# A change to a kernel

A Trainium2 kernel in raw Bass. Each change is traced through the code before it is run; then its result is given, and at the end why.

## The inputs

From the reference program:

~~~python
D_MODEL = 1024
BATCH = 1
SEQ = 512
DEPTH = 1
PLE_DIM = 256
M_HEADS = 4
M_HEAD_DIM = 128
M_WIDTH = M_HEADS * M_HEAD_DIM
M_CONV = 4
M_CHUNK = 64
DA_HEADS = 4
DA_HEAD_DIM = 64
DA_V_DIM = 2 * DA_HEAD_DIM
DA_QK_WIDTH = DA_HEADS * 2 * DA_HEAD_DIM
DA_WIDTH = DA_HEADS * DA_V_DIM
Q_BLOCK = 128
REL_BUCKETS = 32
REL_MAX_DIST = 128
D_FF = 2816
FFN_CONV = 3
N_BRANCHES = 2
EPS = 1e-6
NEG_BIG = -1e30
SPLITS = (M_WIDTH, M_WIDTH, M_WIDTH, M_WIDTH, M_HEADS, M_HEADS,
          DA_QK_WIDTH, DA_QK_WIDTH, DA_WIDTH, N_BRANCHES * D_MODEL)
IN_COLS = sum(SPLITS)
_first_inputs = first_inputs
DEPTH_2 = 2
N_MIXERS = 3
BLOCK = 128
NORM_EPS = 1e-6
SB_HEADS = 16
SB_HEAD_DIM = 64
SB_WIDTH = SB_HEADS * SB_HEAD_DIM
MLA_HEADS = 8
MLA_NOPE_DIM = 128
MLA_ROPE_DIM = 64
MLA_QK_DIM = MLA_NOPE_DIM + MLA_ROPE_DIM
MLA_V_DIM = 128
MLA_Q_RANK = 256
MLA_KV_RANK = 128
MLA_WIDTH = MLA_HEADS * MLA_V_DIM
ROPE_THETA = 10000.0
SWA_HEADS = 16
SWA_KV_HEADS = 4
SWA_HEAD_DIM = 64
H_A = 8
def setup_inputs(seed=0):
    out = dict(first_inputs(seed))
    for name, value in second_inputs(seed + 1).items():
        if name != "x":
            out[name + "_2"] = value
    for name, value in third_inputs(seed + 2).items():
        if name != "x":
            out[name + "_3"] = value
    return out
def setup_inputs(seed=0):
    import zlib
    import numpy as np
    out = dict(_drawn_inputs(seed))
    spreads = {}
    factors = {'m_conv_b': 7.518,
     'norm_ple_g': 8.0,
     'l0_norm_2': 8.0,
     'l1_norm_2': 8.0,
     'l1_q_a_norm_2': 8.0,
     'l1_kv_a_norm_2': 8.0,
     'l1_q_head_norm_2': 8.0,
     'l1_k_head_norm_2': 8.0,
     'norm_post_g_3': 23.424,
     'b_ada_3': 8.0,
     'norm_pre_g_3': 8.0,
     'sgu_ln_g_3': 6.527,
     'sgu_ln_b_3': 6.444,
     'sgu_b_3': 6.519,
     'fox_b_f_3': 3.939,
     'gnorm_a_g_3': 5.737,
     'gnorm_b_g_3': 5.94}
    for name, (base, spread) in spreads.items():
        noise = np.random.default_rng([zlib.crc32(name.encode()), seed]).standard_normal(out[name].shape)
        drawn = base * np.exp(spread * noise) if base else spread * noise
        out[name] = __import__('jax').numpy.asarray(drawn.astype(out[name].dtype))
    for name, factor in factors.items():
        out[name] = (out[name] * factor).astype(out[name].dtype)
    return out
~~~

## The kernel

This version passes the check below. Parts that the changes do not touch are left out, as marked.

~~~python
from contextlib import ExitStack
import numpy as np
import concourse.bass as bass
from concourse import mybir
F32 = mybir.dt.float32
F32R = mybir.dt.float32r
ALU = mybir.AluOpType
ACT = mybir.ActivationFunctionType
AX = mybir.AxisListType
P = 128
S = 512
D = 1024
DT = D // P
NQ = S // P
# ... lines 15 to 18 left out
M_HEADS, M_W, M_CONV = 4, 512, 4
DA_HEADS, DA_W, DA_D = 4, 512, 64
# ... lines 21 to 24 left out
MLA_HEADS, MLA_ROPE = 8, 64
# ... lines 26 to 28 left out
EPS = 1e-6
NEG = -1e30
NREL = P + S
BLK = [S - P * i for i in range(NQ)]
OFF = [0, 512, 896, 1152]
ZOFF = [0, 512, 1024, 896]
STRIPS = sum(BLK)
NADA = 36
PCOLS = dict(
# ... lines 38 to 40 left out
    eps=1, eps2=1, eps_da=1, rel=4)
CCOLS = dict(ident=128, ones=128, tri=128, nots=128, neg=128, flip=128, causal=128, trig=512)
NCONR = 768
def offsets(cols):
    at, out = 0, {}
# ... lines 46 to 50 left out
COFF, NCON = offsets(CCOLS)
G_IF, G_OG, G_VM, G_MQK = 0, 1, 3, 5
G_VD, G_DQK = 9, 11
# ... lines 54 to 60 left out
G_FFN2 = G_OUT3 + 4
G_FF = G_FFN2 + 3 * CH
G_U, G_VG, G_FV, G_FQK, G_OUT4 = (G_FF + 1, G_FF + 4), G_FF + 2, G_FF + 5, G_FF + 7, G_FF + 11
FOX_TILES = FOX_HEADS * NQ
# ... lines 65 to 70 stand in the diff
ARENA_N = 17472
def build(nc, x_in, p_in, par_in, con_in, hot_in, rows_in, sguw_in, w_in, ada_in, rel_tmp, out, stage):
    with ExitStack() as ctx:
        def sb(name, shape, dt=F32):
            return ctx.enter_context(nc.sbuf_tensor(name, shape, dt))
        sems = {}
        def sem(name):
            if name not in sems:
                sems[name] = ctx.enter_context(nc.semaphore(name))
            return sems[name]
        X = sb("X", [P, DT, S])
        HH = sb("HH", [P, DT, S], F32R)
        HL = sb("HL", [P, DT, S], F32R)
        YH = sb("YH", [P, DT, S], F32R)
        YL = sb("YL", [P, DT, S], F32R)
# ... lines 86 to 89 left out
        CON = sb("CON", [P, NCON])
# ... lines 91 to 94 left out
        COLS = sb("COLS", [P, 64])
        SHIFT = sb("SHIFT", [P, 48], F32R)
        ARENA = sb("ARENA", [P, ARENA_N])
        PS = ctx.enter_context(nc.psum_tensor("PS", [P, 8, S], F32))
        PSF = PS[:, :, :].rearrange("p b n -> p (b n)")
        def par(name, i=0, rows=slice(0, P)):
            return PAR[rows, bass.ds(POFF[name] + i, 1)]
        def con(name):
            return CON[:, COFF[name]:COFF[name] + CCOLS[name]]
        IDENT, ONES, CAUSAL, NEGM = (con(n) for n in ("ident", "ones", "causal", "neg"))
# ... lines 105 to 107 left out
        LAT = 5
        def pick(h, k):
            return CON[0:k, COFF["ident"] + h:COFF["ident"] + h + 1].to_broadcast([k, P])
        class Carve:
            def __init__(self, at=0):
                self.at = at
            def __call__(self, n):
                piece = ARENA[:, self.at:self.at + n]
                self.at += n
                assert self.at <= ARENA_N, self.at
                return piece
            def tiles(self, k, n=S):
                return self(k * n).rearrange("p (k n) -> p k n", k=k)
        a = Carve(ARENA_N - 10 * S)
        ACC2, FIRST, SQ, ACC1, NT, NRS = a(S), a(S), a.tiles(3), a(S), a.tiles(3), a(S)
# ... lines 123 to 136 stand in the diff
        a = Carve()
        CV, GE, GT = a.tiles(4), a.tiles(2), a.tiles(2)
        ada_at = a.at
        a = Carve(ada_at + 3 * 2048)
        PIN = a.tiles(2)
        a = Carve(14 * S)
        ADA = [a(2048) for _ in range(3)]
        CROW = a(D)
        CROWP = PSF[:, 4 * S:4 * S + D]
        ACC = ARENA[:, ada_at:ada_at + DT * S].rearrange("p (k n) -> p k n", k=DT)
# ... lines 147 to 161 left out
        LNB, SGW, SGB = a.tiles(2), a(1024).rearrange("p (h i) -> p h i", h=8), a(512).rearrange("p (q i) -> p q i", q=4)
# ... lines 163 to 169 left out
        def psb(b, rows=slice(0, P)):
            return PS[rows, b, :]
        @block.sync
        def _(sp):
# ... lines 174 to 177 left out
            sp.dma_start(CON[:, :], con_in).then_inc(sem("con_dma"), 16)
            sp.dma_start(WT[1][:, :], w_in[1]).then_inc(sem("w_dma1"), 16)
            def panel(g, s):
                sp.wait_ge(sem("w_lo"), g - 1)
                sp.dma_start(WT[s][:, :], w_in[bass.ds(g, 1)].rearrange("a p n -> (a p) n")).then_inc(sem(f"w_dma{s}"), 16)
# ... lines 183 to 200 left out
            def ada(aidx, s, first=False):
                if not first:
                    sp.wait_ge(sem("ada_used"), aidx - 2)
                sp.dma_start(ADA[s], ada_in[bass.ds(aidx, 1)].rearrange("a p n -> (a p) n")).then_inc(sem(f"ada_dma{s}"), 16)
# ... lines 205 to 222 left out
        def _(pool):
            def low(g, s, width=PANEL):
                pool.wait_ge(sem("w_hi"), g + 1)
                for c in range(0, width, PANEL // 4):
                    e = slice(c, c + PANEL // 4)
# ... lines 228 to 230 left out
            with pool.Fori(0, (n_panels - 1) // 2) as i:
                low(2 * i + 1, 1)
                low(2 * i + 2, 0)
            if n_panels % 2 == 0:
# ... lines 235 to 246 stand in the diff
            def take():
                t = tiles[0]
                tiles[0] += 1
                b = t % 2
                if t >= 2:
                    pe.wait_ge(sem(f"a_free{b}"), t // 2)
                return b
            def exact3(o, w, r, first, last):
                i0 = nc.tensor.matmul(o, w[0], r[0], start=first, stop=False, skip_group_check=True)
                nc.tensor.matmul(o, w[0], r[1], start=False, stop=False, skip_group_check=True)
                i2 = nc.tensor.matmul(o, w[1], r[0], start=False, stop=last, skip_group_check=True)
                return i0, i2
            def wtile(s, kt, ncol, k, c0, c1, base=0):
                w = lambda t: t[s][:, base + k * ncol + c0:base + k * ncol + c1]
                return w(WH), w(WL)
            def used(g, i0):
                if not (isinstance(g, int) and g == 0):
                    i0.then_inc(sem("w_used"), 1)
            def feature_tiles(g, s, kt, ncol, rh, rl, cols, base=0, first_of_panel=True, bank=None, done="a_done"):
                for j, c in enumerate(cols):
                    b = take() if bank is None else bank(j)
                    for k in range(kt):
                        if kt == DT:
                            h_tile(k)
                        i0, i2 = exact3(psb(b), wtile(s, kt, ncol, k, c, c + P, base), (rh(k), rl(k)), k == 0, k == kt - 1)
                        if first_of_panel and j == 0 and k == 0:
                            used(g, i0)
                    i2.then_inc(sem(done), 1)
            def token_tiles(g, s, kt, ncol, width, nt):
                per = S // width
                for t0 in range(0, NQ, per):
                    for c in range(0, ncol, width):
                        b = take()
                        for q in range(per):
                            tok = slice(P * (t0 + q), P * (t0 + q + 1))
                            for k in range(kt):
                                h_tile(k)
                                i0, i2 = exact3(PS[:, b, q * width:(q + 1) * width], (nt[0][:, k, tok], nt[1][:, k, tok]),
# ... lines 285 to 287 left out
                        i2.then_inc(sem("a_done"), 1)
            h_hi, h_lo = (lambda k: HH[:, k, :]), (lambda k: HL[:, k, :])
            y_hi, y_lo = (lambda k: YH[:, k, :]), (lambda k: YL[:, k, :])
            def square(k):
                pe.wait_ge(sem("sq_ready"), n["sq"] + k + 1)
# ... lines 293 to 311 left out
            def raw_tile(g, c, b, src=(HH, HL), ncol=256, opens=False, sums=None, last=False, shift=None):
# ... lines 313 to 320 left out
                for k in range(DT):
                    h_tile(k)
                    w = wtile(s, DT, ncol, k, c, c + P)
                    i0 = nc.tensor.matmul(psb(b), w[0], src[0][:, k, :], start=k == 0, stop=False, skip_group_check=True)
                    i1 = nc.tensor.matmul(psb(b), w[0], src[1][:, k, :], start=False, stop=False, skip_group_check=True)
                    i2 = nc.tensor.matmul(psb(b), w[1], src[0][:, k, :], start=False, stop=k == DT - 1, skip_group_check=True)
# ... lines 327 to 330 left out
                    if sums == "tiles":
# ... lines 332 to 334 left out
                i2.then_inc(sem("a_done"), 1)
# ... lines 336 to 345 left out
            def panel_h(g):
                open_panel(g)
                feature_tiles(g, g % 2, 8, 256, h_hi, h_lo, (0, P))
            def v_panel(g):
                open_panel(g)
                token_tiles(g, g % 2, 8, 256, 256, (HH, HL))
            def out_gemm(g0, src, ready):
                for g in range(g0, g0 + 4):
                    open_panel(g)
                    for c in (0, P):
                        b = take()
                        for k in range(DT):
                            if g == g0 and c == 0:
                                pe.wait_ge(sem(ready), k + 1)
                            i0, i2 = exact3(psb(b), wtile(g % 2, 8, 256, k, c, c + P), (src[0][:, k, :], src[1][:, k, :]), k == 0, k == DT - 1)
                            if c == 0 and k == 0:
                                used(g, i0)
                        i2.then_inc(sem("a_done"), 1)
            fresh_h()
            open_panel(G_IF)
# ... lines 366 to 368 left out
            panel_h(G_OG + 1)
            for g in (G_VM, G_VM + 1):
                v_panel(g)
            pe.wait_ge(sem("hot_dma"), 16)
# ... lines 373 to 426 stand in the diff
                h, i = (v + 1) // NQ + 1, (v + 1) % NQ
                if h >= DA_HEADS:
                    return
                g = G_DQK + h
                for step in range(DA_STEPS[i], DA_STEPS[i + 1]):
                    c, k = divmod(step, DT)
                    if step == 0:
                        open_panel(g)
                    if k == 0:
                        dq["b"] = take()
                    i0, i2 = exact3(psb(dq["b"]), wtile(g % 2, 8, 256, k, P * c, P * c + P), (h_hi(k), h_lo(k)), k == 0, k == DT - 1)
                    if step == 0:
                        used(g, i0)
                    if k == DT - 1:
                        i2.then_inc(sem("a_done"), 1)
            def da_score(v):
# ... lines 443 to 447 left out
                for c in range(2):
                    r = slice(64 * c, 64 * c + 64)
                    m = nc.tensor.matmul(PS[:, b + c, 0:w], QB_[r, h % 2, P * j:w], KB_[r, h % 2, 0:w], start=True, stop=False,
                                         skip_group_check=True)
                pe.wait_ge(sem("dbias_ready"), h + 1)
                o = 512 * (h % 2) + 384 - P * j
                for c in range(2):
                    for part in (LBH, LBL):
                        m = nc.tensor.matmul(PS[:, b + c, 0:w], FLIP_R, part[:, o:o + w], start=False, stop=part is LBL,
                                             skip_group_check=True)
# ... lines 458 to 468 left out
            def da_squares(h):
                b = take()
                pe.wait_ge(sem("dsq_ready"), h + 1)
                nc.tensor.matmul(psb(b), ONES, SQB_, start=True, stop=True).then_inc(sem("a_done"), 1)
# ... lines 473 to 527 left out
                        i2.then_inc(sem("a_done"), 1)
# ... lines 529 to 607 left out
                    i2.then_inc(sem("a_done"), 1)
# ... lines 609 to 625 left out
                m.then_inc(sem("a_done"), 1)
# ... lines 627 to 637 left out
                        i2.then_inc(sem("a_done"), 1)
# ... lines 639 to 655 left out
                m.then_inc(sem("a_done"), 1)
# ... lines 657 to 662 left out
                m.then_inc(sem("a_done"), 1)
# ... lines 664 to 722 left out
            raw_tile(G_FF, 0, take(), ncol=P, opens=True, sums="tiles", shift=(1, SHIFT_BANKS[0]))
# ... lines 724 to 742 left out
                m.then_inc(sem("a_done"), 1)
            fq = dict(b=0)
            def fox_panel(v):
# ... lines 746 to 749 left out
                for step in range(FOX_STEPS[i], FOX_STEPS[i + 1]):
# ... lines 751 to 755 left out
                    i0, i2 = exact3(psb(fq["b"]), wtile(g % 2, 8, 256, k, P * c, P * c + P), (h_hi(k), h_lo(k)), k == 0, k == DT - 1)
# ... lines 757 to 759 left out
                        i2.then_inc(sem("a_done"), 1)
# ... lines 761 to 792 left out
            for v in range(FOX_TILES):
# ... lines 794 to 797 left out
                if v == 6:
                    gate_sums(0, range(4), take()).then_inc(sem("a_done"), 1)
                pe.wait_ge(sem("pn_ready"), n["att"] + v + 1)
                pe.wait_ge(sem("pt_ready"), n["att"] + v - 1)
# ... lines 802 to 809 left out
            gate_sums(1, (3,), b).then_inc(sem("a_done"), 1)
            g = open_panel(G_OUT4)
            ba, bb = take(), take()
            for ks in (range(4), range(4, DT)):
                for c, b in ((0, ba), (P, bb)):
                    for k in ks:
                        pe.wait_ge(sem("gy_ready"), k + 1)
                        i0, i2 = exact3(psb(b), wtile(g % 2, 8, 256, k, c, c + P), (y_hi(k), y_lo(k)), k == 0, k == DT - 1)
                        if c == 0 and k == 0:
                            used(g, i0)
                    if k == DT - 1:
                        i2.then_inc(sem("a_done"), 1)
            for g in range(G_OUT4 + 1, G_OUT4 + 4):
                open_panel(g)
                feature_tiles(g, g % 2, 8, 256, y_hi, y_lo, (0, P))
            norm_sum(two_parts=True)
            ffn(G_FFN3, sums="tiles", shift=2)
# ... lines 827 to 838 stand in the diff
                act.wait_ge(sem(f"w_dma{s}"), 16 * (g // 2 + 1))
                if g >= 2:
                    act.wait_ge(sem("w_used"), g - 1)
                nc.scalar.copy(WH[s][:, 0:width], WT[s][:, 0:width]).then_inc(sem("w_hi"), 1)
            def next_panel(g):
                if g + 1 < n_panels:
                    high(g + 1, (g + 1) % 2)
            def take():
                t = tiles[0]
                tiles[0] += 1
                act.wait_ge(sem("a_done"), t + 1)
                return t % 2
            def skip(k):
                tiles[0] += k
            def free(i, b):
                i.then_inc(sem(f"a_free{b}"), 1)
# ... lines 855 to 859 left out
            def square(src, k):
                if k >= 4:
                    act.wait_ge(sem("sq_acc"), n["acc"] + k - 3)
                f(SQ[:, (k - 1) % 3, :] if k else ACC1, src[:, k, :], ACT.Square).then_inc(sem("sq_ready"), 1)
# ... lines 864 to 872 left out
            def raw(gain, k0=0, k1=DT, dst=HH):
                for k in range(k0, k1):
                    fresh(k)
                    f(dst[:, k, :], X[:, k, :], ACT.Copy, scale=gain(k)).then_inc(sem("hh_ready"), 1)
                    square(X, k)
            def raw_after_post(gain, meanwhile):
                for k in range(DT):
                    fresh(k)
                    f(HH[:, k, :], X[:, k, :], ACT.Copy, scale=gain(k)).then_inc(sem("hh_ready"), 1)
                    f(SQP[:, k, :], X[:, k, :], ACT.Square).then_inc(sem("sq_ready"), 1)
# ... lines 883 to 887 left out
            def root():
                act.wait_ge(sem("ms_ready"), n["ms"])
                f(NRS, psb(3), ACT.Sqrt, scale=1.0 / D, bias=par("eps")).then_inc(sem("root_ready"), 1)
# ... lines 891 to 902 left out
                            act.wait_ge(sem("a_done"), last + 1)
# ... lines 904 to 922 left out
            def v_panel(g, dst, c0):
                next_panel(g)
                for q in range(2):
                    b = take()
                    free(nc.scalar.copy(dst[:, 2 * q:2 * q + 2, c0:c0 + 256], PS[:, b, :].rearrange("p (t n) -> p t n", t=2)), b)
# ... lines 928 to 943 left out
            def og_last():
                b = take_raw()
                free(f(OG[:, 1, :], psb(b), ACT.Sigmoid), b)
                next_panel(G_OG + 1)
            normalise(last=2, meanwhile=og_last)
            act.wait_ge(sem("az_ready"), 1)
            act.dma_start(HOT[0:33, 0:NREL], hot_in).then_inc(sem("hot_dma"), 16)
            f(LROW[4][0:4, :], LROW[4][0:4, :], ACT.Exp, scale=-1.0)
            act.drain()
            f(LROW[4][0:4, :], LROW[4][0:4, :], ACT.Ln, bias=1.0).then_inc(sem("lf_ready"), 1)
            for q in range(2):
# ... lines 955 to 997 stand in the diff
                next_panel(g)
                for dst, sc in ((Q, scale), (K, 1.0)):
                    b = take()
                    f(dst[:, w % 2, :], psb(b), ACT.Copy, scale=sc).then_inc(sem(f"a_free{b}"), 1)
                act.drain().then_inc(sem(name), 2)
            def da_root(h):
                b = take()
                c = (1.0 - LAM_INIT) ** 2
                free(f(RSB_, psb(b), ACT.Sqrt, scale=1.0 / (P * c), bias=par("eps_da")), b)
                act.drain().then_inc(sem("drs_ready"), 1)
            def da_square(h):
                act.wait_ge(sem("dh_ready"), h + 1)
                f(SQB_, HB_[:, h % 2, :], ACT.Square).then_inc(sem("dsq_ready"), 1)
# ... lines 1011 to 1023 left out
            def da_exp(v):
# ... lines 1025 to 1027 left out
                for c in range(2):
                    f(SS[:, p + c, 0:w], PS[:, 2 + p + c, 0:w], ACT.Exp, bias=COLS[:, 16 + p + c:17 + p + c],
                      accum_out=COLS[:, p + c:p + c + 1]).then_inc(sem("dp_ready"), 1)
# ... lines 1031 to 1094 left out
                            act.wait_ge(sem("a_done"), t0 + 4 * c + q + 1)
# ... lines 1096 to 1173 left out
            f(FIRST, psb(3), ACT.Sqrt, scale=1.0 / D, bias=par("eps")).then_inc(sem("first_ready"), 1)
# ... lines 1175 to 1234 left out
            free(f(RQ, psb(b), ACT.Sqrt, scale=1.0 / Q_RANK, bias=par("eps")), b)
            b = take()
            free(f(RK, psb(b), ACT.Sqrt, scale=1.0 / KV_RANK, bias=par("eps")), b)
# ... lines 1238 to 1322 left out
            f(STAT[:, 40:44], STAT[:, 40:44], ACT.Sqrt, bias=par("eps")).then_inc(sem("lr_ready"), 1)
# ... lines 1324 to 1338 left out
            def fox_exp(v):
                j = v % NQ
                act.wait_ge(sem("nm_ready"), n["att"] + v + 1)
                act.wait_ge(sem("ptr_ready"), n["att"] + v - 1)
                f(PB_[:, v % 2, 0:P * (j + 1)], PS[:, 2 + v % 2, 0:P * (j + 1)], ACT.Exp, scale=FOX_D ** -0.5,
                  bias=COLS[:, 16 + j:17 + j], accum_out=COLS[:, j:j + 1]).then_inc(sem("pe_exp"), 1)
            def gate_square(q, k, src):
                f(GSQ[:, 4 * q + k, :], src[:, k, :], ACT.Square).then_inc(sem("gsq_ready"), 1)
            def gate_root(q):
                b = take()
                free(f(LNB[:, q, :], psb(b), ACT.Sqrt, scale=1.0 / 512, bias=par("eps")), b)
# ... lines 1350 to 1353 left out
            for v in range(FOX_TILES):
# ... lines 1355 to 1367 left out
                act.wait_ge(sem("ptr_ready"), n["att"] + v + 1)
                nc.scalar.copy(PT_[:, v % 2, 0:P * (j + 1)], PS[:, 4 + v % 2, 0:P * (j + 1)]).then_inc(sem("pt_ready"), 1)
# ... lines 1370 to 1372 left out
            for k in range(4):
                act.wait_ge(sem("gn_ready"), k + 1)
                nc.scalar.copy(YH[:, 4 + k, :], YB[:, k, :]).then_inc(sem("gh_ready"), 1)
            for q in range(4):
                next_panel(G_OUT4 + q)
                skip(2)
# ... lines 1379 to 1382 left out
            settle(DT - 2)
            root()
            raw_after_post(lambda k: MOD[:, 56 + k:57 + k], lambda: high(G_FFN3 + 1, (G_FFN3 + 1) % 2))
            ffn(G_FFN3, False, lambda k: MOD[:, 48 + k:49 + k], opened=True)
# ... lines 1387 to 1399 stand in the diff
                dve.wait_ge(sem("a_done"), t + 1)
                return t % 2
            def skip(k):
                tiles[0] += k
            def free(i, b):
                i.then_inc(sem(f"a_free{b}"), 1)
            def root():
                n["root"] += 1
                dve.wait_ge(sem("root_ready"), n["root"])
# ... lines 1409 to 1416 left out
            def raw_lo(k, gain, dst=(HH, HL)):
                dve.wait_ge(sem("hh_ready"), n["hh"] + k + 1)
                stt(out=dst[1][:, k, :], in0=X[:, k, :], scalar=gain(k), in1=dst[0][:, k, :].bitcast(F32),
                    op0=ALU.mult, op1=ALU.subtract).then_inc(sem("h_ready"), 1)
            def accumulate(k):
                dve.wait_ge(sem("sq_ready"), n["sq"] + k + 1)
                if k:
                    tt(ACC1, ACC1, SQ[:, (k - 1) % 3, :], ALU.add).then_inc(sem("sq_acc"), 1)
            def normalise(gain, shift=None, meanwhile=None):
                for k in range(DT + 2):
# ... lines 1427 to 1431 left out
                    if k >= 2:
                        j = k - 2
                        dve.wait_ge(sem("hh_ready"), n["hh"] + j + 1)
                        hh = HH[:, j, :].bitcast(F32)
# ... lines 1436 to 1445 left out
            def split(src, k, done=None):
                nc.vector.tensor_copy(YH[:, k, :], src)
                dve.drain()
                i = tt(YL[:, k, :], src, YH[:, k, :].bitcast(F32), ALU.subtract)
                if done:
                    i.then_inc(sem(done), 1)
# ... lines 1452 to 1460 left out
            def add_out(gain, dst=(HH, HL), meanwhile=None):
# ... lines 1462 to 1470 left out
                trail(DT - 1, gain, dst)
            def conv(dst, b, taps, bias, w):
                ts(dst, psb(b), w(taps - 1), bias, ALU.mult, ALU.add)
                for d in range(1, taps):
                    dve.drain()
                    i = stt(out=dst[:, d:S], in0=PS[:, b, 0:S - d], scalar=w(taps - 1 - d), in1=dst[:, d:S], op0=ALU.mult, op1=ALU.add)
# ... lines 1477 to 1482 stand in the diff
                dve.drain()
                trail(k, mix)
            root()
            z, az, li = LROW[0][0:4, :], LROW[4][0:4, :], LROW[5][0:4, :]
# ... lines 1487 to 1489 left out
            free(ts(li, PS[0:4, b, :], par("b_i", 0, slice(0, 4)), None, ALU.add), b)
# ... lines 1491 to 1493 left out
            nc.vector.tensor_copy(CONR[:, :], CON[:, 0:NCONR]).then_inc(sem("conr_ready"), 1)
# ... lines 1495 to 1507 left out
            tt(u, li, cum, ALU.subtract).then_inc(sem("u_ready"), 1)
# ... lines 1509 to 1511 left out
            nc.vector.tensor_tensor_scan(li, u, z, 0.0, ALU.max, ALU.max)
            dve.drain()
            ts(nm, li, -1.0, None, ALU.mult)
            dve.drain()
# ... lines 1516 to 1574 stand in the diff
            dve.drain()
            for q in range(2):
                nc.vector.tensor_reduce(COLS[:, 25 + q:26 + q], TB_[:, 64 * q:64 * q + 64], AX.X, ALU.add)
            dve.drain().then_inc(sem("lams_ready"), 1)
            dve.wait_ge(sem("lame_ready"), 1)
            tt(COLS[:, 24:25], COLS[:, 26:27], COLS[:, 25:26], ALU.subtract)
            dve.drain()
            ts(COLS[:, 24:25], COLS[:, 24:25], -LAM_INIT, None, ALU.add)
            skip(4 + 2)
            dve.wait_ge(sem("bt_dma"), 16)
# ... lines 1585 to 1592 left out
            def da_out(h):
                dve.wait_ge(sem("do_ready"), h + 1)
                nc.vector.tensor_copy(HB_[:, h % 2, :], psb(7)).then_inc(sem("dh_ready"), 1)
            def da_bias(h):
# ... lines 1597 to 1599 left out
                tt(LBL[:, part], BT[:, h, :], LBH[:, part].bitcast(F32), ALU.subtract).then_inc(sem("dbias_ready"), 1)
            def da_softmax(v):
# ... lines 1602 to 1606 left out
                ts(COLS[:, 16 + p:18 + p], COLS[:, 20 + p:22 + p], -1.0, None, ALU.mult).then_inc(sem("dnm_ready"), 1)
# ... lines 1608 to 1616 left out
                stt(out=AJ[:, j % 2, 0:w], in0=SS[:, p + 1, 0:w], scalar=r1, in1=AJ[:, j % 2, 0:w],
                    op0=ALU.mult, op1=ALU.add).then_inc(sem("aj_ready"), 1)
# ... lines 1619 to 1648 left out
            for jp in range(4):
# ... lines 1650 to 1654 left out
                for j in range(2):
                    dst = MIX[:, 2 * jp + j, :]
# ... lines 1657 to 1691 left out
                    dve.wait_ge(sem("a_done"), t0 + q + 1)
# ... lines 1693 to 1700 left out
                            dve.wait_ge(sem("a_done"), t0 + 4 * c + q + 1)
# ... lines 1702 to 1712 left out
                            dve.wait_ge(sem("a_done"), t0 + 4 * c + 2 + q + 1)
# ... lines 1714 to 2123 left out
    q0, k0, v0, o0, i0, f0, dq, dk, dv, ga = np.cumsum([0, 512, 512, 512, 512, 4, 4, 512, 512, 512])
# ... lines 2125 to 2206 left out
    half = MLA_ROPE // 2
# ... lines 2208 to 2248 left out
    rel_tmp = nc.dram_tensor("rel_rows", (DA_HEADS, NREL), F32).ap()
# ... lines 2250 to 2253 left out
~~~

## The check

Each version is built for the chip and then run in the instruction-level simulator with its race detector on. The run must end, and the outputs must be finite and agree with the reference within bounds. A version can fail by a data race, a semaphore race, a deadlock, NaN or inf, wrong values, a read of memory that it has not written, or a refusal by the build. The simulator fills memory that was never written with NaN and refuses most reads of bytes that still belong to an earlier tile.

## Change 1, to the kernel above

~~~diff
--- before.py
+++ after.py
@@ -65,6 +65,7 @@
 DA_TILES = DA_HEADS * NQ
 DA_STEPS = (0, 5, 10, 16, 16)
 SHIFT_BANKS = (2, 6, 7)
+M_V = P + 1
 FOX_STEPS = (0, 3, 6, 8, 10, 12, 14, 16)
 G_FFN3 = G_OUT4 + 4
 NPANEL = G_FFN3 + 3 * CH
@@ -123,14 +124,23 @@
         SQ2 = ARENA[:, 10240:10240 + 2 * S].rearrange("p (k n) -> p k n", k=2)
         SQP = ARENA[:, 8704:8704 + 8 * S].rearrange("p (k n) -> p k n", k=8)
         a = Carve()
-        VM, OG, QB, KB = a.tiles(NQ, M_W), a.tiles(4), a.tiles(2), a.tiles(2)
-        AMB, ARG, CQ, HB = a(STRIPS), a(STRIPS), a.tiles(2), a.tiles(2)
-        SQB, EGB, RSB, TB = a(S), a(S), a(S), a(S)
-        LROW = [a(S) for _ in range(5)] + [ARG[:, 0:S]]
+        VM = a(NQ * M_HEADS * M_V).rearrange("p (e h n) -> p e h n", e=NQ, h=M_HEADS)
+        OG, QB, KB = a.tiles(4), a.tiles(2), a.tiles(2)
+        AMB, ARG, CQ = a(STRIPS), [a(STRIPS) for _ in range(2)], a.tiles(2)
+        NUM = a(M_HEADS * NQ * M_V).rearrange("p (h t n) -> p h t n", h=M_HEADS, t=NQ)
+        lrow_at = a.at
+        LROW = [a(S) for _ in range(5)] + [ARG[0][:, 0:S]]
+        SQJ = a(P)
+        MCOL = ARENA[:, ARENA_N - 64:ARENA_N].rearrange("p (c n) -> p c n", c=4)
         a = Carve()
-        VD, BT, QB_, KB_ = a.tiles(NQ, DA_W), a.tiles(4), a.tiles(2), a.tiles(2)
-        SS, AJ, AT, HB_ = a.tiles(4), a.tiles(2), a.tiles(2), a.tiles(2)
-        SQB_, RSB_, TB_ = a(S), a(S), a(S)
+        AJ, AT = a.tiles(2), a.tiles(2)
+        a = Carve(NQ * M_HEADS * M_V + 4 * S)
+        BT, QB_, KB_, SS = a.tiles(4), a.tiles(2), a.tiles(2), a.tiles(4)
+        SQB_ = a(S)
+        a = Carve(lrow_at)
+        VD, RSB_ = a.tiles(NQ, DA_W), a(S)
+        a = Carve(ARENA_N - 1600)
+        HB_, TB_ = a.tiles(2), a(S)
         HOT = ARENA[:, ARENA_N - 1600:ARENA_N - 1600 + 2 * NREL]
         a = Carve()
         GS, MIX, MT = a.tiles(4), a.tiles(8), a.tiles(2)
@@ -235,12 +245,8 @@
                 low(n_panels - 1, 1)
         @block.tensor
         def _(pe):
-            n = dict(phase=0, sq=0, acc=0, h=0, pending=False)
+            n = dict(sq=0, acc=0, h=0, pending=False)
             tiles = [0]
-            def end_phase():
-                n["phase"] += 1
-                pe.drain().then_inc(sem("phase_end"), 1)
-                pe.wait_ge(sem("phase_end"), 3 * n["phase"])
             def open_panel(g):
                 pe.wait_ge(sem("w_lo"), g + 1)
                 return g
@@ -373,54 +379,75 @@
             for a0, a1, b in ((0, 512, 2), (512, NREL, 3)):
                 m = nc.tensor.matmul(PS[0:4, b, 0:a1 - a0], PAR[0:33, POFF["rel"]:POFF["rel"] + 4], HOT[0:33, a0:a1], start=True, stop=True)
             m.then_inc(sem("rel_mm"), 1)
-            pe.wait_ge(sem("u_ready"), 1)
+            pe.wait_ge(sem("u_ready"), 2)
             for i in range(NQ):
-                m = nc.tensor.matmul(PS[:, 7, 4 * i:4 * i + 4], LROW[1][0:4, P * i:P * (i + 1)], CON[0:4, COFF["ident"]:COFF["ident"] + 4],
-                                     start=True, stop=True)
+                for r, o in ((1, 0), (3, 16)):
+                    m = nc.tensor.matmul(PS[:, 7, o + 4 * i:o + 4 * i + 4], LROW[r][0:4, P * i:P * (i + 1)], CON[0:4, COFF["ident"]:COFF["ident"] + 4],
+                                         start=True, stop=True, skip_group_check=True)
             m.then_inc(sem("ucol_mm"), 1)
-            panel_h(G_MQK)
-            pe.wait_ge(sem("u_ready"), 2)
-            pe.wait_ge(sem("relrow_ready"), 1)
-            for h in range(M_HEADS):
-                q, k_ = QB[:, h % 2, :], KB[:, h % 2, :]
+            def m_tile(h, q):
+                g = G_MQK + h
+                if q == 0:
+                    open_panel(g)
+                feature_tiles(g, g % 2, 8, 256, h_hi, h_lo, (P * q,), first_of_panel=q == 0)
+            def m_max(h):
                 if h:
                     pe.wait_ge(sem("arg_ready"), NQ * h)
                 nc.tensor.matmul(psb(2), pick(h, 4), LROW[2][0:4, :], start=True, stop=True).then_inc(sem("mb_ready"), 1)
-                pe.wait_ge(sem("ucol_ready"), 1)
-                if h >= 2:
-                    pe.wait_ge(sem("mrs_ready"), h - 1)
-                nc.tensor.matmul(psb(7), pick(h, 4), LROW[3][0:4, :], start=True, stop=True).then_inc(sem("eg_mm"), 1)
+            def m_score(h):
                 pe.wait_ge(sem("mqk_ready"), 2 * (h + 1))
-                for i in range(NQ + 1):
-                    if i == 2:
-                        if h < M_HEADS - 1:
-                            panel_h(G_MQK + h + 1)
-                        if h:
-                            pe.wait_ge(sem("msq_ready"), h)
-                            pe.wait_ge(sem("eg_ready"), h + 1)
-                            nc.tensor.matmul(psb(7), ONES, SQB, start=True, stop=True).then_inc(sem("mms"), 1)
-                    if i < NQ:
-                        u = NQ * h + i
-                        if u >= 2:
-                            pe.wait_ge(sem("am_ready"), u - 1)
-                        nc.tensor.matmul(PS[:, 3 + i % 2, 0:BLK[i]], k_[:, P * i:P * (i + 1)], q[:, P * i:S],
-                                         start=True, stop=True).then_inc(sem("sc_ready"), 1)
-                    if i == 1:
-                        continue
-                    for e in ((0, 1) if i == 2 else (i - 1,) if i else ()):
-                        pe.wait_ge(sem("am_ready"), NQ * h + e + 1)
-                        if e == 0 and h:
-                            pe.wait_ge(sem("mh_ready"), h)
-                        am = AMB[:, OFF[e]:OFF[e] + BLK[e]]
-                        nc.tensor.matmul(PS[:, 5, P * e:S], VM[:, e, P * h:P * (h + 1)], am, start=e == 0, stop=e == NQ - 1,
-                                         skip_group_check=True)
-                        m = nc.tensor.matmul(PS[:, 6, P * e:S], ONES, am, start=e == 0, stop=e == NQ - 1, skip_group_check=True)
+                for i in range(NQ):
+                    u = NQ * h + i
+                    if u >= 2:
+                        pe.wait_ge(sem("am_ready"), u - 1)
+                    nc.tensor.matmul(PS[:, 3 + i % 2, 0:BLK[i]], KB[:, h % 2, P * i:P * (i + 1)], QB[:, h % 2, P * i:S],
+                                     start=True, stop=True).then_inc(sem("sc_ready"), 1)
+            def m_values(h):
+                if h:
+                    pe.wait_ge(sem("num_ready"), h)
+                for t in range(NQ):
+                    pe.wait_ge(sem("am_ready"), NQ * h + t + 1)
+                    for e in range(t + 1):
+                        o = OFF[e] + P * (t - e)
+                        m = nc.tensor.matmul(PS[:, 5 + t // 2, M_V * (t % 2):M_V * (t % 2) + M_V], AMB[:, o:o + P], VM[:, e, h, :],
+                                             start=e == 0, stop=e == t, skip_group_check=True)
                 m.then_inc(sem("nd_ready"), 1)
-            pe.wait_ge(sem("msq_ready"), M_HEADS)
-            nc.tensor.matmul(psb(7), ONES, SQB, start=True, stop=True).then_inc(sem("mms"), 1)
-            end_phase()
-            for g in (G_VD, G_VD + 1):
-                v_panel(g)
+            def vd_tile(q, half):
+                g = G_VD + q
+                if half == 0:
+                    open_panel(g)
+                b = take()
+                for t in range(2):
+                    tok = slice(P * (2 * half + t), P * (2 * half + t + 1))
+                    for k in range(DT):
+                        i0, i2 = exact3(PS[:, b, 256 * t:256 * t + 256], (HH[:, k, tok], HL[:, k, tok]), wtile(g % 2, 8, 256, k, 0, 256),
+                                        k == 0, k == DT - 1)
+                        if half == 0 and t == 0 and k == 0:
+                            used(g, i0)
+                i2.then_inc(sem("a_done"), 1)
+            m_tile(0, 0)
+            m_tile(0, 1)
+            m_max(0)
+            m_tile(1, 0)
+            for h in range(M_HEADS):
+                m_score(h)
+                if h + 1 < M_HEADS:
+                    m_max(h + 1)
+                    m_tile(h + 1, 1)
+                else:
+                    vd_tile(0, 1)
+                m_values(h)
+                if h + 2 < M_HEADS:
+                    m_tile(h + 2, 0)
+                elif h + 2 == M_HEADS:
+                    vd_tile(0, 0)
+            vd_tile(1, 0)
+            for h in range(M_HEADS):
+                pe.wait_ge(sem("scaled_ready"), h + 1)
+                for t in range(NQ):
+                    m = nc.tensor.transpose(PS[:, 4 + h, P * t:P * (t + 1)], NUM[:, h, t, 0:P], IDENT)
+                m.then_inc(sem("mt_ready"), 1)
+            vd_tile(1, 1)
             panel_h(G_DQK)
             dq = dict(b=0)
             def da_panel(v):
@@ -827,12 +854,8 @@
             norm_sum(two_parts=True)
         @block.scalar
         def _(act):
-            n = dict(phase=0, nt=0, ms=0, acc=0, ru=0, rr=0, att=0, x=0)
+            n = dict(nt=0, ms=0, acc=0, ru=0, rr=0, att=0, x=0)
             tiles = [0]
-            def end_phase():
-                n["phase"] += 1
-                act.drain().then_inc(sem("phase_end"), 1)
-                act.wait_ge(sem("phase_end"), 3 * n["phase"])
             def f(o, i, fn, **kw):
                 return nc.scalar.activation(o, i, fn, **kw)
             def high(g, s, width=PANEL):
@@ -955,43 +978,61 @@
                 b = take()
                 free(f(OG[:, 2 + q, :], psb(b), ACT.Sigmoid), b)
             for q in range(2):
-                v_panel(G_VM + q, VM, 256 * q)
+                next_panel(G_VM + q)
+                for e in range(2):
+                    b = take()
+                    free(nc.scalar.copy(VM[:, 2 * e:2 * e + 2, 2 * q:2 * q + 2, 0:P], PS[:, b, :].rearrange("p (t h n) -> p t h n", t=2, h=2)), b)
             act.wait_ge(sem("relrow_ready"), 1)
             act.dma_start(rel_tmp, HOT[0:4, NREL:2 * NREL]).then_inc(sem("rel_out"), 16)
             act.wait_ge(sem("ucol_mm"), 1)
-            nc.scalar.copy(COLS[:, 32:48], PS[:, 7, 0:16]).then_inc(sem("ucol_ready"), 1)
+            nc.scalar.copy(COLS[:, 32:48], PS[:, 7, 0:16])
+            f(MCOL[:, 0, :].rearrange("p (h t) -> p t h", t=NQ), PS[:, 7, 16:32].rearrange("p (t h) -> p t h", t=NQ), ACT.Exp)
+            act.drain().then_inc(sem("ucol_ready"), 1)
+            skip(2 * M_HEADS)
+            def m_silu(h, q):
+                act.wait_ge(sem("mcv_ready"), 2 * h + q + 1)
+                f((QB, KB)[q][:, h % 2, :], CQ[:, q, :], ACT.Silu).then_inc(sem("mqk_ready"), 1)
+            def m_exp(h):
+                for i in range(NQ):
+                    e = ARG[h % 2][:, OFF[i]:OFF[i] + BLK[i]]
+                    act.wait_ge(sem("arg_ready"), NQ * h + i + 1)
+                    f(e, e, ACT.Exp).then_inc(sem("dm_ready"), 1)
+            def m_num(h):
+                act.wait_ge(sem("nd_ready"), h + 1)
+                nc.scalar.copy(NUM[:, h, :, :].rearrange("p (c t) n -> p c (t n)", c=2), PS[:, 5:7, 0:2 * M_V]).then_inc(sem("num_ready"), 1)
+                act.drain()
+                for t in range(NQ):
+                    f(SQJ, NUM[:, h, t, 0:P], ACT.Square, accum_out=MCOL[:, 1, NQ * h + t:NQ * h + t + 1])
+            def vd_copy(q, half):
+                b = take()
+                free(nc.scalar.copy(VD[:, 2 * half:2 * half + 2, 256 * q:256 * q + 256], PS[:, b, :].rearrange("p (t n) -> p t n", t=2)), b)
             next_panel(G_MQK)
-            skip(2)
-            def silus(h):
-                for q, dst in ((0, QB), (1, KB)):
-                    act.wait_ge(sem("mcv_ready"), 2 * h + q + 1)
-                    f(dst[:, h % 2, :], CQ[:, q, :], ACT.Silu).then_inc(sem("mqk_ready"), 1)
-            def m_root():
-                act.wait_ge(sem("mms"), n.setdefault("mms", 0) + 1)
-                n["mms"] += 1
-                f(RSB, psb(7), ACT.Sqrt, scale=1.0 / P, bias=par("eps")).then_inc(sem("mrs_ready"), 1)
-            silus(0)
+            m_silu(0, 0)
+            m_silu(0, 1)
+            m_exp(0)
+            next_panel(G_MQK + 1)
+            m_silu(1, 0)
             for h in range(M_HEADS):
-                act.wait_ge(sem("eg_mm"), h + 1)
-                f(EGB, psb(7), ACT.Exp).then_inc(sem("eg_ready"), 1)
-                for i in range(NQ):
-                    act.wait_ge(sem("arg_ready"), NQ * h + i + 1)
-                    f(ARG[:, OFF[i]:OFF[i] + BLK[i]], ARG[:, OFF[i]:OFF[i] + BLK[i]], ACT.Exp).then_inc(sem("dm_ready"), 1)
-                if h < M_HEADS - 1:
-                    next_panel(G_MQK + h + 1)
-                    skip(2)
-                if h:
-                    m_root()
-                if h < M_HEADS - 1:
-                    silus(h + 1)
-                act.wait_ge(sem("mh_ready"), h + 1)
-                f(SQB, HB[:, h % 2, :], ACT.Square).then_inc(sem("msq_ready"), 1)
-            m_root()
-            end_phase()
-            act.wait_ge(sem("rel_out"), 16)
-            act.dma_start(BT, bass.AP(rel_tmp.tensor, 1, [[1, P], [NREL, DA_HEADS], [1, S]])).then_inc(sem("bt_dma"), 16)
-            for q in range(2):
-                v_panel(G_VD + q, VD, 256 * q)
+                if h + 1 < M_HEADS:
+                    m_exp(h + 1)
+                    m_silu(h + 1, 1)
+                else:
+                    vd_copy(0, 1)
+                    act.wait_ge(sem("rel_out"), 16)
+                    act.dma_start(BT, bass.AP(rel_tmp.tensor, 1, [[1, P], [NREL, DA_HEADS], [1, S]])).then_inc(sem("bt_dma"), 16)
+                m_num(h)
+                if h + 2 < M_HEADS:
+                    next_panel(G_MQK + h + 2)
+                    m_silu(h + 2, 0)
+                elif h + 2 == M_HEADS:
+                    next_panel(G_VD)
+                    vd_copy(0, 0)
+            act.drain().then_inc(sem("msq_ready"), 1)
+            next_panel(G_VD + 1)
+            act.wait_ge(sem("mden_ready"), 1)
+            f(MCOL[:, 3, :], MCOL[:, 3, :], ACT.Sqrt, scale=1.0 / P).then_inc(sem("mrs_ready"), 1)
+            for half in range(2):
+                vd_copy(1, half)
             act.wait_ge(sem("lams_ready"), 1)
             f(COLS[:, 25:27], COLS[:, 25:27], ACT.Exp).then_inc(sem("lame_ready"), 1)
             def qk_copy(g, Q, K, w, name, scale=1.0):
@@ -1387,13 +1428,9 @@
             root()
         @block.vector
         def _(dve):
-            n = dict(phase=0, root=0, hh=0, sq=0, att=0)
+            n = dict(root=0, hh=0, sq=0, att=0)
             tiles = [0]
             ts, tt, stt = nc.vector.tensor_scalar, nc.vector.tensor_tensor, nc.vector.scalar_tensor_tensor
-            def end_phase():
-                n["phase"] += 1
-                dve.drain().then_inc(sem("phase_end"), 1)
-                dve.wait_ge(sem("phase_end"), 3 * n["phase"])
             def take():
                 t = tiles[0]
                 tiles[0] += 1
@@ -1477,6 +1514,7 @@
                 return i
             def log_sigmoid_begin(z, az, name):
                 stt(out=az, in0=z, scalar=-1.0, in1=z, op0=ALU.mult, op1=ALU.max).then_inc(sem(name), 1)
+            nc.vector.memset(VM[:, :, :, P:P + 1], 1.0)
             dve.wait_ge(sem("par_dma"), 16)
             mix = lambda k: par("norm_mix", k)
             for k in range(DT):
@@ -1516,59 +1554,75 @@
             tt(negm, nm, cum, ALU.subtract)
             dve.drain().then_inc(sem("u_ready"), 1)
             skip(2 + 4)
-            def m_conv(h):
-                for q in range(2):
-                    b = take()
-                    k = 4 * q + h
-                    if h:
-                        dve.wait_ge(sem("mqk_ready"), 2 * (h - 1) + q + 1)
-                    i = conv(CQ[:, q, :], b, M_CONV, par("conv_b", k), lambda j: par("conv_w", 8 * j + k))
-                    free(i, b)
-                    dve.drain().then_inc(sem("mcv_ready"), 1)
-            def m_finish(h):
-                dve.wait_ge(sem("mrs_ready"), h + 1)
-                nc.vector.reciprocal(RSB, RSB)
-                dve.drain()
-                stt(out=TB, in0=HB[:, h % 2, :], scalar=par("m_norm", h), in1=RSB, op0=ALU.mult, op1=ALU.mult)
-                dve.drain()
-                tt(TB, TB, OG[:, h, :], ALU.mult)
-                dve.drain()
-                split(TB, h)
-                dve.drain().then_inc(sem("mfin"), 1)
+            def m_conv(h, q):
+                b = take()
+                k = 4 * q + h
+                if h:
+                    dve.wait_ge(sem("mqk_ready"), 2 * (h - 1) + q + 1)
+                i = conv(CQ[:, q, :], b, M_CONV, par("conv_b", k), lambda j: par("conv_w", 8 * j + k))
+                free(i, b)
+                dve.drain().then_inc(sem("mcv_ready"), 1)
+            def m_arg(h):
+                dve.wait_ge(sem("mb_ready"), h + 1)
+                for i in range(NQ):
+                    ts(ARG[h % 2][:, OFF[i]:OFF[i] + BLK[i]], PS[:, 2, P * i:S], COLS[:, 32 + 4 * i + h:33 + 4 * i + h], 0.0,
+                       ALU.add, ALU.min).then_inc(sem("arg_ready"), 1)
+            def m_weights(h):
+                for i in range(NQ):
+                    o = OFF[i]
+                    dve.wait_ge(sem("dm_ready"), NQ * h + i + 1)
+                    tt(ARG[h % 2][:, o:o + P], ARG[h % 2][:, o:o + P], CAUSAL, ALU.mult)
+                    dve.wait_ge(sem("sc_ready"), NQ * h + i + 1)
+                    if h and i == 0:
+                        dve.wait_ge(sem("nd_ready"), h)
+                    dve.drain()
+                    stt(out=AMB[:, o:o + BLK[i]], in0=PS[:, 3 + i % 2, 0:BLK[i]], scalar=float(P) ** -0.5, in1=ARG[h % 2][:, o:o + BLK[i]],
+                        op0=ALU.mult, op1=ALU.mult).then_inc(sem("am_ready"), 1)
             dve.wait_ge(sem("rel_mm"), 1)
             nc.vector.tensor_copy(HOT[0:4, NREL:NREL + S], PS[0:4, 2, :])
             nc.vector.tensor_copy(HOT[0:4, NREL + S:2 * NREL], PS[0:4, 3, 0:P])
             dve.drain().then_inc(sem("relrow_ready"), 1)
-            m_conv(0)
+            m_conv(0, 0)
+            m_conv(0, 1)
             dve.wait_ge(sem("ucol_ready"), 1)
+            m_arg(0)
+            m_conv(1, 0)
             for h in range(M_HEADS):
-                dve.wait_ge(sem("mb_ready"), h + 1)
-                for i in range(NQ):
-                    ts(ARG[:, OFF[i]:OFF[i] + BLK[i]], PS[:, 2, P * i:S], COLS[:, 32 + 4 * i + h:33 + 4 * i + h], 0.0,
-                       ALU.add, ALU.min).then_inc(sem("arg_ready"), 1)
-                for i in range(NQ):
-                    o = OFF[i]
-                    dve.wait_ge(sem("dm_ready"), NQ * h + i + 1)
-                    tt(ARG[:, o:o + P], ARG[:, o:o + P], CAUSAL, ALU.mult)
-                    dve.wait_ge(sem("sc_ready"), NQ * h + i + 1)
+                m_weights(h)
+                if h + 1 < M_HEADS:
                     dve.drain()
-                    stt(out=AMB[:, o:o + BLK[i]], in0=PS[:, 3 + i % 2, 0:BLK[i]], scalar=float(P) ** -0.5, in1=ARG[:, o:o + BLK[i]],
-                        op0=ALU.mult, op1=ALU.mult).then_inc(sem("am_ready"), 1)
-                if h < M_HEADS - 1:
-                    m_conv(h + 1)
-                if h:
-                    m_finish(h - 1)
-                dve.wait_ge(sem("nd_ready"), h + 1)
-                dve.wait_ge(sem("eg_ready"), h + 1)
-                stt(out=EGB, in0=psb(6), scalar=-1.0, in1=EGB, op0=ALU.mult, op1=ALU.max)
-                dve.drain()
-                tt(EGB, psb(6), EGB, ALU.max)
-                dve.drain()
-                nc.vector.reciprocal(EGB, EGB)
-                dve.drain()
-                tt(HB[:, h % 2, :], psb(5), EGB, ALU.mult).then_inc(sem("mh_ready"), 1)
-            m_finish(M_HEADS - 1)
-            end_phase()
+                    m_arg(h + 1)
+                    m_conv(h + 1, 1)
+                if h + 2 < M_HEADS:
+                    m_conv(h + 2, 0)
+            dve.wait_ge(sem("msq_ready"), 1)
+            eg, msq, den, scl = (MCOL[:, c, :] for c in range(4))
+            nq = NUM[:, :, :, P:P + 1].rearrange("p h t n -> p (h t n)")
+            stt(out=den, in0=nq, scalar=-1.0, in1=nq, op0=ALU.mult, op1=ALU.max)
+            dve.drain()
+            tt(den, den, eg, ALU.max)
+            dve.drain()
+            ts(den, den, 1e18, None, ALU.min)
+            dve.drain()
+            tt(scl, den, den, ALU.mult)
+            dve.drain()
+            stt(out=scl, in0=scl, scalar=EPS * P, in1=msq, op0=ALU.mult, op1=ALU.add)
+            dve.drain().then_inc(sem("mden_ready"), 1)
+            dve.wait_ge(sem("mrs_ready"), 1)
+            nc.vector.reciprocal(scl, scl)
+            dve.drain()
+            for h in range(M_HEADS):
+                for t in range(NQ):
+                    c = NQ * h + t
+                    i = ts(NUM[:, h, t, 0:P], NUM[:, h, t, 0:P], scl[:, c:c + 1], None, ALU.mult)
+                i.then_inc(sem("scaled_ready"), 1)
+            for h in range(M_HEADS):
+                dve.wait_ge(sem("mt_ready"), h + 1)
+                stt(out=OG[:, h, :], in0=PS[:, 4 + h, :], scalar=par("m_norm", h), in1=OG[:, h, :], op0=ALU.mult, op1=ALU.mult)
+                dve.drain()
+                split(OG[:, h, :], h)
+            dve.drain()
+            dve.wait_ge(sem("rel_out"), 16)
             lam = POFF["lam"]
             for q in range(2):
                 tt(TB_[:, 64 * q:64 * q + 64], PAR[:, lam + 128 * q:lam + 128 * q + 64], PAR[:, lam + 128 * q + 64:lam + 128 * q + 128], ALU.mult)
~~~

### Trace

1. Inventory, in diff order.
   - Constants: `M_V = 129`.
   - Carves: VM gains a 129th column per head, ARG becomes two buffers, NUM, SQJ and MCOL are new, and the DA buffers move.
   - PE helpers: `end_phase` goes.
   - PE m phase: `u_ready` 2 is awaited early, bank 7 gets 32 columns, and `relrow_ready`, `eg_mm`, `eg_ready`, `mh_ready` and `mms` waits go. `m_max` uses bank 2, scores use banks 3 and 4, values use 5 and 6, transposes use 4 to 7, and VD tiles are interleaved.
   - ACT: new order of exps, silus, NUM copies, squares, BT DMA and VD copies.
   - DVE: VM ones memset, split conv/arg/weights, MCOL arithmetic, scaling, an output pass through OG, and a `rel_out` wait.

2. Arena addresses.
   - VM 0–2064, OG to 4112, QB to 5136, KB to 6160, AMB to 7440.
   - ARG 7440–8720 and 8720–10000, CQ to 11024, NUM to 13088, LROW[0..4] to 15648, SQJ to 15776.
   - HOT 15872–17152, MCOL 17408–17472.
   - DA side: AJ/AT 0–2048, BT 4112–6160, QB_ to 7184, KB_ to 8208, SS to 10256, SQB_ to 10768.
   - VD 13088–15136, RSB_ to 15648, HB_ 15872–16896, TB_ to 17408.
   All of it ends within 17472, and OG and NUM are clear of every DA buffer.

3. Does VD destroy LROW while PE still reads it? The last reader is `m_max(3)`, issued in trip h=2. `vd_tile(0, 0)` follows it, and ACT copies only after that tile's `a_done`. The Trainium skill's TensorE page says matmuls complete in program order, so the copy is ordered. Closed.

4. Does the BT DMA overwrite QB/KB while in use? It is issued after `vd_copy(0, 1)`. PE issues that tile after `m_score(3)`, and the DMA waits `rel_out` 16. Closed. TB_ over the HOT rows is covered by the DVE's own `rel_out` wait.

5. Tile counts. PE order is (0,0),(0,1),(1,0),(1,1),(2,0),(2,1),(3,0),(3,1), then vd 00,01,10,11. DVE convs follow (0,0),(0,1),(1,0), then (1,1),(2,0), then (2,1),(3,0), then (3,1). ACT skips 8 and copies 00,01,10,11. DVE later skips 4+2. All agree. Panels open as 5,6,7,8,9,10 with one `used` each, and ACT calls `next_panel` for 5 through 10 in order.

6. Deadlock around h=0. `m_score(0)` needs `mqk_ready` 2, from `m_silu(0, 1)`, from conv(0,1). `m_arg(0)` needs `mb_ready` 1, which PE posts before `m_tile(1, 0)`. `m_exp(0)` needs `arg_ready` 4. `m_max(1)` waits `arg_ready` 4, already posted. `m_weights(0)` needs `sc_ready` and `dm_ready`, both supplied. Last trip: `m_values(3)` waits `num_ready` 3 and `am_ready` 16, and ACT's `vd_copy(0, 1)` depends only on a tile PE issues before it. No cycle.

7. MCOL. Column 0 is written by the ACT Exp before the `ucol_ready` drain. Column 1 gets one `accum_out` per (h, t), 16 in all, drained into `msq_ready`. Columns 2 and 3 are written by DVE before they are read. NUM column 128 comes from the ones column of VM, memset at the DVE's start. NUM index h·4+t matches the `p (h t)` order of Exp. The algebra x/sqrt(msq/P + EPS·den²) matches the old norm of x/den.

8. Which accesses did the removed PE wait `pe.wait_ge(sem("relrow_ready"), 1)` protect? PE writes `PS[0:4, 2, ...]` and `PS[0:4, 3, ...]` for the relative rows and posts `rel_mm`. DVE then does `nc.vector.tensor_copy(HOT[0:4, NREL:NREL + S], PS[0:4, 2, :])` and the bank 3 copy, and only afterwards posts `relrow_ready`. Before the change PE waited for that before writing banks 2 and 3.

9. What orders the new bank 2 writer, `m_max(0)`? It executes `nc.tensor.matmul(psb(2), pick(h, 4), ...)` with no wait, since `if h:` is false. Waits ahead of it on PE:
   - `u_ready` 2: DVE posts it before waiting for `rel_mm`, hence before the bank 2 copy.
   - `open_panel(5)`: `w_lo` 6 derives from `w_hi` 6, posted by ACT in `next_panel(G_VM + 1)`, which stands above ACT's `relrow_ready` wait.
   - `take()` for `m_tile(0, 0)` and `m_tile(0, 1)`: these need the frees of the last VM tiles, which ACT posts, also above its `relrow_ready` wait.
   - `h_tile`: its body is left out. HH/HL for this phase were already consumed by the panels before.
   None of these carries the DVE's bank 2 read.

10. Could a later edge help? The first PE wait reached after that DVE copy is the `take()` in `m_tile(1, 0)`, which needs the conv(0,0) free. It stands one instruction after `m_max(0)`. Bank 3 is safe: `m_score(0)` waits `mqk_ready`, which passes through conv and therefore follows the copies. Bank 2 alone is exposed, as a PE write against a DVE read of partitions 0–3. The 48 matmuls of the two tiles make the overlap unlikely in time, but time is not an order. The Trainium skill's PSUM page says software must guard one bank × quadrant between engines and that nothing arbitrates.

11. Remaining banks.
   - Bank 7: ucol read by ACT, then `ucol_ready`, DVE and the later chain precede the transposes.
   - Banks 5 and 6: `num_ready` guards reuse, and `msq_ready` through `scaled_ready` guards the transposes.
   - Bank 4: `am_ready` 16 is awaited before the transposes.
   - Bank 2 for h ≥ 1: `arg_ready` 4h guards it.
   ARG[h%2] reuse at h+2 is by DVE itself after its drained weights. AMB reuse waits `nd_ready` h.

12. Weighing. Layout, counts, arithmetic and progress hold on the printed lines. One pair is found unordered: the DVE's relative-row read of bank 2 and PE's `m_max(0)` write. It is present on every schedule as a missing edge, so the race detector is expected to report a data race there, with no earlier failure found.

Verdict before the run: it fails with a data race (chance of passing: 10 in 100).

### Result

The version failed with a data race.

~~~text
PsumBankConflict: PSUM bank conflict (core 0): PE WRITE(PS) and the earlier DVE READ(PS) both use PSUM bank 2, partitions 0-31, and nothing orders them: the earlier instruction is DVE instruction #51 and engine PE is only synchronized with DVE instructions through #50.
Prior Instruction I-11534 : DVE TensorCopy wait:S[rel_mm]>=1 out=[dt.float32@ARENA_set+16512:[[17472, 4], [1, 512]]] in=[dt.float32@PS_set+1024:[[4096, 4], [1, 512]]] 
Current Instruction I-678 :  PE Matmult out=[dt.float32@PS_set+1024:[[4096, 128], [1, 512]]] in=[dt.float32@ARENA_set+14112:[[17472, 4], [1, 512]], dt.float32@CON_set:[[1408, 4], [0, 128]]] start_tensor_calc=True stop_tensor_calc=True tile_size=(32, 128) tile_position=(0, 0)  update:S[mb_ready]++1
~~~

## Why change 1 failed

Another version passed the same check. Against the failing version:

~~~diff
--- before.py
+++ after.py
@@ -130,7 +130,7 @@
         NUM = a(M_HEADS * NQ * M_V).rearrange("p (h t n) -> p h t n", h=M_HEADS, t=NQ)
         lrow_at = a.at
         LROW = [a(S) for _ in range(5)] + [ARG[0][:, 0:S]]
-        SQJ = a(P)
+        SQJ = LROW[4]
         MCOL = ARENA[:, ARENA_N - 64:ARENA_N].rearrange("p (c n) -> p c n", c=4)
         a = Carve()
         AJ, AT = a.tiles(2), a.tiles(2)
@@ -390,6 +390,7 @@
                 if q == 0:
                     open_panel(g)
                 feature_tiles(g, g % 2, 8, 256, h_hi, h_lo, (P * q,), first_of_panel=q == 0)
+            pe.wait_ge(sem("relrow_ready"), 1)
             def m_max(h):
                 if h:
                     pe.wait_ge(sem("arg_ready"), NQ * h)
@@ -1002,7 +1003,7 @@
                 nc.scalar.copy(NUM[:, h, :, :].rearrange("p (c t) n -> p c (t n)", c=2), PS[:, 5:7, 0:2 * M_V]).then_inc(sem("num_ready"), 1)
                 act.drain()
                 for t in range(NQ):
-                    f(SQJ, NUM[:, h, t, 0:P], ACT.Square, accum_out=MCOL[:, 1, NQ * h + t:NQ * h + t + 1])
+                    f(SQJ[:, P * t:P * (t + 1)], NUM[:, h, t, 0:P], ACT.Square, accum_out=MCOL[:, 1, NQ * h + t:NQ * h + t + 1])
             def vd_copy(q, half):
                 b = take()
                 free(nc.scalar.copy(VD[:, 2 * half:2 * half + 2, 256 * q:256 * q + 256], PS[:, b, :].rearrange("p (t n) -> p t n", t=2)), b)
~~~

The new PE phase drops `pe.wait_ge(sem("relrow_ready"), 1)`, which stood ahead of the bank 2 matmul in the passing kernel. PE writes the relative rows into `PS[0:4, 2, ...]` and posts `rel_mm`. DVE instruction I-11534 copies bank 2 into `HOT`. Instruction I-678, from `m_max(0)`, then overwrites bank 2, and its only wait is skipped by `if h:`.

The last DVE increment PE has taken is `u_ready` 2, posted just before that copy. This fits the message: synchronized through #50, while the copy is #51. The addresses fit too: 16512 = 15872 + 640 is `HOT[.., NREL]`, and 14112 = 13088 + 1024 is `LROW[2]`.

The repair's wait on `relrow_ready` runs before the first `m_tile`. `relrow_ready` follows a DVE drain after both copies, so this cures the fault. It closes no cycle, because those copies need only `rel_mm`, already issued.

The deciding rule is in the message and in the Trainium skill's PSUM page: two engines on one bank × quadrant must be ordered by software, and the hardware does not stall. A chip could read wrong rows or raise `PSUM_COLLISION` if the accesses meet. The matmuls in between make that rare (not run).

The trace in hindsight. The cause was right: steps 8 to 10 decided it, by listing the waits from `u_ready` 2 up to `m_max(0)`; the message confirms the bank 2 pair and the `u_ready` limit. It names bank 2 first, as step 10 predicted.

Step 1 is false where it lists among PE's dropped waits "`eg_mm`, `eg_ready`, `mh_ready` and `mms` waits go": on PE `eg_mm` and `mms` were increments, awaited by ACT, while PE's dropped waits also included those on `mrs_ready` and `msq_ready`. Step 10 is false where it calls the `take()` in `m_tile(1, 0)` the first PE wait that follows the DVE copy, one instruction after `m_max(0)`: `open_panel(6)` stands between them, and its `w_lo` 7 derives from the `w_hi` that ACT posts in `next_panel(G_MQK)`, below ACT's own `relrow_ready` wait. That wait also stands after `m_max(0)`, so the conclusion holds.

The address sums in step 2 and the 48 matmuls in step 10 recount correctly. Step 9 rests partly on the left-out body of `h_tile`; the message settles that it brings no ordering past #50. The successive Square writes to one `SQJ` were never tested by the trace (not run).

To carry over. When a rewrite reorders a phase and drops a PE wait, find which PSUM bank reads that wait covered, and check that some remaining wait before the next matmul into each bank follows the reader's instruction.
